# A change to a kernel

A Trainium2 kernel in Tile for eight cores. Each change is traced through the code before it is run; then its result is given, and at the end why.

## The inputs

From the reference program:

~~~python
D_MODEL = 1024
BATCH = 1
SEQ = 512
DEPTH = 1
RWKV_HEAD_DIM = 64
RWKV_HEADS = D_MODEL // (2 * RWKV_HEAD_DIM)
RWKV_WIDTH = RWKV_HEADS * RWKV_HEAD_DIM
DECAY_LORA = 64
ICLR_LORA = 64
GATE_LORA = 128
GN_EPS = 64e-5
N_DIR = 2
DA_HEAD_DIM = 64
DA_HEADS = D_MODEL // (4 * DA_HEAD_DIM)
DA_V_DIM = 2 * DA_HEAD_DIM
DA_QK_WIDTH = DA_HEADS * 2 * DA_HEAD_DIM
DA_V_WIDTH = DA_HEADS * DA_V_DIM
SUBLN_EPS = 1e-5
Q_BLOCK = 128
ROPE_THETA = 500000.0
ROPE_DIM = DA_HEAD_DIM // 4
D_FF = 4 * D_MODEL
PLE_DIM = 256
N_BRANCH = 2
RMS_EPS = 1e-6
RWKV_COLS = 3 * RWKV_WIDTH + N_DIR * DECAY_LORA + N_DIR * ICLR_LORA + GATE_LORA
DA_COLS = 2 * DA_QK_WIDTH + DA_V_WIDTH
GATE_COLS = N_BRANCH * D_MODEL
IN_COLS = RWKV_COLS + DA_COLS + GATE_COLS
kernel_name = "hybrid_rwkv7_diffattn_gated_encoder"
~~~

The reference program's inputs, by name, type and shape, before any split over the cores:

~~~text
x: bfloat16 [1, 512, 1024]
p: bfloat16 [1, 1, 512, 256]
norm_mix: bfloat16 [1, 1024]
w_in: bfloat16 [1, 1024, 5504]
shift_mu_prev: bfloat16 [1, 1920]
shift_mu_next: bfloat16 [1, 1920]
rwkv_w0: bfloat16 [1, 2, 512]
rwkv_w2: bfloat16 [1, 2, 64, 512]
rwkv_a0: bfloat16 [1, 2, 512]
rwkv_a2: bfloat16 [1, 2, 64, 512]
rwkv_g2: bfloat16 [1, 128, 512]
rwkv_k_k: bfloat16 [1, 512]
rwkv_k_a: bfloat16 [1, 512]
rwkv_r_k: bfloat16 [1, 8, 64]
rwkv_ln_w: bfloat16 [1, 512]
rwkv_ln_b: bfloat16 [1, 512]
rwkv_w_o: bfloat16 [1, 512, 1024]
da_lq1: bfloat16 [1, 64]
da_lk1: bfloat16 [1, 64]
da_lq2: bfloat16 [1, 64]
da_lk2: bfloat16 [1, 64]
da_subln_w: bfloat16 [1, 128]
da_w_o: bfloat16 [1, 512, 1024]
w_out: bfloat16 [1, 1024, 1024]
norm_ffn: bfloat16 [1, 1024]
w_ff1: bfloat16 [1, 1024, 4096]
w_ff2: bfloat16 [1, 4096, 1024]
norm_ple: bfloat16 [1, 1024]
w_ple_gate: bfloat16 [1, 1024, 1024]
w_ple_proj: bfloat16 [1, 256, 1024]
norm_final: bfloat16 [1024]
~~~

## The kernel

This version passes the check below. Parts that the changes do not touch are left out, as marked.

~~~python
import math
import numpy as np
import ml_dtypes
from concourse import mybir
import concourse.bass as bass
ALU = mybir.AluOpType
AF = mybir.ActivationFunctionType
BF = mybir.dt.bfloat16
F32 = mybir.dt.float32
ALL = ("core_a", "core_b", "hbm")
G8 = [list(range(8))]
def input_shard_spec():
    return {
        "x": (None, ALL, None),
        "p": (None, None, ALL, None),
        "rwkv_w0": (None, None, ALL),
        "rwkv_w2": (None, None, None, ALL),
        "rwkv_a0": (None, None, ALL),
        "rwkv_a2": (None, None, None, ALL),
        "rwkv_g2": (None, None, ALL),
        "rwkv_k_k": (None, ALL),
        "rwkv_k_a": (None, ALL),
# ... lines 23 to 28 left out
def _consts():
# ... lines 30 to 34 left out
    S, T = s[:, None], t[None, :]
    D = d[:, None]
    strict = np.where(D == 0, S < T, S > T).astype(np.float32)
    incl = np.where(D == 0, S <= T, S >= T).astype(np.float32)
    m4 = np.concatenate([strict, incl, strict, incl], axis=1)
    lv, lvt = [], []
    for l in (1, 2, 4, 8, 16, 32):
        same = (S // (2 * l)) == (T // (2 * l))
        lo = same & ((S // l) % 2 == 1) & ((T // l) % 2 == 0)
        hi = same & ((S // l) % 2 == 0) & ((T // l) % 2 == 1)
# ... lines 45 to 76 left out
def kernel(tc, ins, outs):
    nc = tc.nc
    PE, V, A, P, SP = nc.tensor, nc.vector, nc.scalar, nc.gpsimd, nc.sync
# ... lines 80 to 83 left out
    scanm_d = nc.inline_tensor(scanm_np)
    CE = math.exp(-0.5)
    with tc.sbuf_pool(name="sb", bufs=1) as sb, tc.psum_pool(name="ps", bufs=1) as pp:
        GROUPS = {
            "s0": ("loA", "hA"), "s1": ("hT", "f2_0"), "s2": ("w_gtb", "w_ff"), "s6": ("w_rw", "w_pg"), "s7": ("w_out", "fin"),
            "b0": ("thw", "lnv", "x1"), "b1": ("lw", "x2"), "b2": ("I_", "x3"), "b4": ("junk", "oo"),
            "d0": ("twd", "x1g"), "d1": ("tha", "n1_sq"), "d2": ("na", "x2g"), "d3": ("kf", "n2_sq"), "d4": ("sqk", "sq3"),
            "d5": ("dgk", "x3g"), "d6": ("kT", "mg"), "d7": ("warm", "mb"), "d8": ("prk", "dq"), "d10": ("e3", "yo"),
            "d11": ("sgd", "rv"), "f0": ("AM", "f1"), "f1": ("PTs", "fR0"), "t1": ("t1", "lno"), "t2": ("t2", "oR"),
            "zu": ("xn", "ZU"), "g0": ("ZR", "f2_1"), "g1": ("ZV", "f2_2"),
        }
        TAGS = {n: g for g, ns in GROUPS.items() for n in ns}
        ROT = {"Xr": 4, "Tmr": 4, "Umr": 4, "pe": 2, "u": 2, "dm": 2}
        def T(name, shape, dt=BF, rot=None):
            if rot:
                return sb.tile(shape, dt, name=name, tag=rot, bufs=ROT[rot])
            return sb.tile(shape, dt, name=name, tag=TAGS.get(name, name))
        def PS(tag, shape=(128, 512), dt=F32):
            return pp.tile(list(shape), dt, name="ps_" + tag, tag=tag, bufs={"r": 5, "o": 3}[tag])
        def nosync(after, before):
            tc.add_manual_dep(after.ins, before.ins.name,
                              mybir.DependencyInfo(mybir.DependencyClass.NoSync, mybir.DependencyReason.DATA), reason="order")
        tanhs = []
        def ld(dst, src, eng=SP):
            return eng.dma_start(out=dst, in_=src)
        def after(later, first):
            tc.add_manual_dep(later.ins, first.ins.name,
                              mybir.DependencyInfo(mybir.DependencyClass.Sync, mybir.DependencyReason.DATA), reason="queue")
            return later
        ET = mybir.EngineType
        with tc.manual_schedule(engines={ET.PE, ET.DVE, ET.Activation, ET.SP}):
            warm = T("warm", [128, 512])
            V.memset(warm[:], 0.0)
            psw = PS("o")
            for i in range(9):
                PE.matmul(psw[:], warm[:, 0:128], warm[:], start=True, stop=True)
            cst = T("cst", [128, big.shape[1]])
            pa = T("pa", [15, 128])
# ... lines 122 to 152 left out
            C = {k: cst[:, o:o + n] for k, (o, n) in offs.items()}
# ... lines 154 to 161 left out
            V.memset(ones[:], 1.0)
            m64 = T("m64", [64, 64])
            V.memset(m64[:], 1.0 / 64)
            m1024 = T("m1024", [128, 128])
            V.memset(m1024[:], 1.0 / 1024)
            m128 = T("m128", [128, 128])
            V.memset(m128[:], 1.0 / 128)
            scanm = T("scanm", [128, 512])
            V.memset(scanm[:], 1.0)
            V.memset(scanm[:, 0::64], 0.0)
            E1 = T("E1", [128, 8, 65])
            V.memset(E1[:, :, 0:1], 1.0)
            V.memset(E1[:, :, 64:65], 1.0)
            Pst = T("Pst", [128, 8, 64])
            V.memset(Pst[0:64, 0, :], 0.0)
            V.memset(Pst[64:128, 7, :], 0.0)
            def pad(name, M=128):
                u = T(name, [128, 514], rot="u")
                V.memset(u[0:M, 0:1], 0.0)
                V.memset(u[0:M, 513:514], 0.0)
                return u
            u_k, u_rv = pad("u_k", 64), pad("u_rv")
            ss = T("ss", [64, 1], F32)
            rs = T("rs", [64, 1], F32)
            junk = T("junk", [64, 1024])
            A.activation(junk[:], x_own[:], AF.Square, accum_out=ss[:])
            V.tensor_scalar(ss[:], ss[:], 1.0 / 1024, 1e-6, op0=ALU.mult, op1=ALU.add)
            P.tensor_tensor(rs[:], ss[:], nhalf[0:64, 0:1], op=ALU.pow)
            ps = PS("o", (128, 8), BF)
            PE.transpose(ps[:], pa[0:8, :], ident[0:8, 0:8])
            gmix = T("gmix", [128, 8], F32)
            V.tensor_copy(gmix[:], ps[:])
            epsc = T("epsc", [128, 4], F32)
            V.memset(epsc[:, 0:1], 64e-5)
            V.memset(epsc[:, 1:2], 1e-6)
            V.memset(epsc[:, 2:3], 1e-5)
            xn = T("xn", [64, 1024])
            V.tensor_scalar(xn[:], x_own[:], rs[:], None, op0=ALU.mult)
# ... lines 200 to 231 left out
            def wload(name, cols, k=8, src=None):
                t = T(name, [128, k, cols])
                ld(t[:], src)
                return t
# ... lines 236 to 269 left out
            MUP = {"wd": 8, "ad": 9, "gd": 10, "r": 40, "k": 41, "v": 42}
            MUN = {"wd": 11, "ad": 12, "gd": 13, "r": 43, "k": 44, "v": 45}
            KK, KA, LNW, LNB, RK, SUB, GF, GP, GO = 50, 51, 52, 53, 54, 14, 0, 8, 16
# ... lines 273 to 285 left out
            def cols(nm, sl):
                return (c0[sl, C0[nm]:C0[nm] + 1], pc[sl, MUP[nm]:MUP[nm] + 1], pc[sl, MUN[nm]:MUN[nm] + 1])
            def diag3(nm, base=None):
                out = []
                for j, col in enumerate(cols(nm, slice(0, 128))):
                    t = T(f"dg_{nm}{j}", [128, 128])
                    V.tensor_scalar(t[:], (ident if base is None else base[:]), col, None, op0=ALU.mult)
                    out.append(t[:])
                return out
            def diag_dup(nm):
                out = []
                for j, col in enumerate(cols(nm, slice(0, 64))):
                    t = T(f"dg_{nm}{j}", [64, 128])
                    V.tensor_scalar(t[:].rearrange("p (a b) -> p a b", a=2),
                                    ident[0:64, 0:64].unsqueeze(1).to_broadcast([64, 2, 64]), col, None, op0=ALU.mult)
                    out.append(t[:])
                return out
# ... lines 303 to 319 left out
            def proj_mm(ps, w, ks, M=128):
                for k in ks:
                    PE.matmul(ps[0:M, :].rearrange("p (r t) -> p r t", r=8), w[:, k, :], hTv[:, :, k, :],
                              start=(k == 0), stop=(k == 7))
            def shift(u, mats, rows, ps):
                for j, o in enumerate((1, 0, 2)):
                    PE.matmul(ps, mats[j], u[rows, o:o + 512], start=(j == 0), stop=(j == 2))
            def shift_lo(j, mats, tag="r"):
                ps = PS(tag)
                pv = ps[:].rearrange("p (r t) -> p r t", r=8)
                PE.matmul(pv, mats[0], loV[:, :, j, :], start=True, stop=False)
                PE.matmul(pv[:, :, 1:64], mats[1], loV[:, :, j, 0:63], start=False, stop=False)
                PE.matmul(pv[:, 1:8, 0:1], mats[1], loV[:, 0:7, j, 63:64], start=False, stop=False)
                PE.matmul(pv[:, :, 0:63], mats[2], loV[:, :, j, 1:64], start=False, stop=False)
                PE.matmul(pv[:, 0:7, 63:64], mats[2], loV[:, 1:8, j, 0:1], start=False, stop=True)
                return ps
            def ch(t):
                return t[:].rearrange("p (n c) -> p n c", n=8)
# ... lines 338 to 367 left out
            I_ = T("I_", [128, 512], F32)
# ... lines 369 to 378 left out
            WC = T("WC", [128, 8], F32)
            A.activation(WC[:], I_[:, 63::64], AF.Exp)
            dgk = T("dgk", [128, 4, 128])
            for t4 in range(4):
                V.tensor_scalar(dgk[:, t4, :], ident, rk4[:, t4:t4 + 1], None, op0=ALU.mult)
            ps_q = PS("o")
            proj_mm(ps_q, w_qk, range(0, 3))
            ps_b = PS("r")
            PE.matmul(ps_b[:], ones[:], dgk[:].rearrange("p a b -> p (a b)"), start=True, stop=True)
            proj_mm(ps_q, w_qk, range(3, 7))
            ZR = T("ZR", [128, 8, 2, 64])
            nbt = T("nbt", [128, 512])
            kkn = T("kkn", [128, 512])
            V.tensor_tensor(nbt[:], na[:], e3[:], op=ALU.mult)
            V.scalar_tensor_tensor(kkn[:], kT[:], pc[:, KK:KK + 1], ps_b[:], op0=ALU.mult, op1=ALU.mult)
            V.tensor_tensor(nbt[:], kkn[:], nbt[:], op=ALU.mult)
            hv = [slice(0, 64), slice(64, 128)]
            iv = [E1[0:64, :, 1:65], E1[64:128, :, 0:64]]
# ... lines 397 to 401 left out
            qk = T("qk", [128, 512])
            sgd = T("sgd", [128, 512])
            def quads(h):
                for j in range(4):
                    for lo_, hi in ((0, 64), (64, 128)):
                        yield j, h * 4 + j, lo_, hi, slice(j * 64, j * 64 + 64)
            def each():
                for n in range(8):
                    for d in range(2):
                        yield n, d * 64, d * 64 + 64
            def c4(ap):
                return ap.rearrange("p (n c) -> p n c", n=4)
            def bc(c, n=8):
                return c.unsqueeze(1).to_broadcast([128, n, 64])
            eye = C["eye2"]
            strict, incl = C["m4"][:, 0:64], C["m4"][:, 64:128]
            AB = T("AB", [128, 8, 64])
            Tm = T("Tm", [128, 8, 64])
            Um = T("Um", [128, 8, 64])
            pAB = []
            for h in range(2):
                pA = PS("r", (128, 256))
                for j, n, lo_, hi, cs in quads(h):
                    PE.matmul(pA[lo_:hi, cs], nbt[lo_:hi, n * 64:n * 64 + 64], ZR[lo_:hi, n, 0, :], start=True, stop=True)
                pB = PS("r", (128, 256))
                for j, n, lo_, hi, cs in quads(h):
                    PE.matmul(pB[lo_:hi, cs], ZR[lo_:hi, n, 0, :], nbt[lo_:hi, n * 64:n * 64 + 64], start=True, stop=True)
                pAB.append((pA, pB))
            def seed(h):
                hs = slice(h * 4, h * 4 + 4)
                pA, pB = pAB[h]
                V.tensor_tensor(AB[:, hs], c4(pA[:]), bc(strict, 4), op=ALU.mult)
                V.tensor_tensor(Tm[:, hs], c4(pB[:]), bc(C["ml"][:, 0:64], 4), op=ALU.mult)
                V.tensor_tensor(Tm[:, hs], Tm[:, hs], bc(eye, 4), op=ALU.add)
                V.transpose(Um[:, hs].rearrange("p n c -> p (n c)"), Tm[:, hs].rearrange("p n c -> p (n c)"))
            seed(0)
            kf = T("kf", [128, 512])
            kd = T("kd", [128, 512])
            kt = T("kt", [128, 512])
            prk = T("prk", [128, 512])
            nosync(P.tensor_scalar(kf[:], tha[:], hp[:, 2:3], hp[:, 3:4], op0=ALU.mult, op1=ALU.add), rk_pow)
            P.tensor_tensor(kd[:], kT[:], kf[:], op=ALU.mult)
            P.tensor_tensor(kt[:], kd[:], e3[:], op=ALU.mult)
            t1 = T("t1", [128, 512])
            t2 = T("t2", [128, 512])
            qr = T("qr", [64, 512])
            kr = T("kr", [64, 512])
            vd = T("vd_t", [128, 4, 128])
            vdT = T("vdT", [128, 512])
            AM = T("AM", [128, 8, 3, 64])
            ZV = T("ZV", [128, 8, 2, 64])
            Vt = T("Vt", [128, 8, 64])
            NBt = T("NBt", [128, 8, 64])
            KTt = T("KTt", [128, 8, 64])
            PTs = T("PTs", [128, 4, 512])
            gT = T("gT", [64, 512])
            bon = T("bon", [64, 512])
            gnA = T("gnA", [64, 512])
            gnB = T("gnB", [64, 512])
            S = {}
            def flat(t):
                return t[:].rearrange("p n c -> p (n c)")
            def f_v():
                ps_v = PS("r")
                shift(u_rv, dg["v"], slice(64, 128), ps_v[0:64, :])
                A.copy(vT[:], ps_v[0:64, :])
            def f_r():
                ps_r = PS("r")
                shift(u_rv, dg["r"], slice(0, 64), ps_r[:])
                A.copy(rT[:], ps_r[:])
                for h in hv:
                    P.tensor_tensor(ZR[h, :, 1, :], ch(rT)[h], iv[hv.index(h)], op=ALU.mult)
                P.tensor_tensor(prk[:], rT[:], kd[:], op=ALU.mult)
            def f_q():
                proj_mm(ps_q, w_qk, range(7, 8))
                A.copy(qk[:], ps_q[:])
            def f_rope():
                ps = PS("o")
                PE.matmul(ps[:], C["rotT"], qk[:], start=True, stop=True)
                V.tensor_tensor(t2[:], ps[:], C["sinT"], op=ALU.mult)
                P.tensor_tensor(t1[:], qk[:], C["cosT"], op=ALU.mult)
                P.tensor_tensor(qr[:], t1[0:64, :], t2[0:64, :], op=ALU.add)
                P.tensor_tensor(kr[:], t1[64:128, :], t2[64:128, :], op=ALU.add)
            def f_dv(ks):
                def f():
                    if ks[0] == 0:
                        S["dv"] = PS("o")
                    proj_mm(S["dv"], w_dv, ks)
                    if ks[-1] == 7:
                        A.copy(vdT[:], S["dv"][:])
                return f
            def f_dvt():
                ps = PS("o", (128, 512), BF)
                for tt in range(4):
                    PE.transpose(ps[:, tt * 128:tt * 128 + 128], vdT[:, tt * 128:tt * 128 + 128], ident)
                A.copy(vd[:].rearrange("p a b -> p (a b)"), ps[:])
            def f_am(i, src, idx, mask):
                def f():
                    ps = PS("r")
                    for n, lo_, hi in each():
                        PE.matmul(ps[lo_:hi, n * 64:n * 64 + 64], src[lo_:hi, n * 64:n * 64 + 64], ZR[lo_:hi, n, idx, :],
                                  start=True, stop=True)
                    V.tensor_tensor(AM[:, :, i, :], ch(ps), bc(mask), op=ALU.mult)
                return f
            def f_vt():
                ps = PS("r")
                for n, lo_, hi in each():
                    PE.matmul(ps[lo_:hi, n * 64:n * 64 + 64], vT[:, n * 64:n * 64 + 64], cen[:], start=True, stop=True)
                A.copy(flat(Vt), ps[:])
            def f_tr(dst, src):
                def f():
                    ps = PS("r", (128, 512), BF)
                    for n, lo_, hi in each():
                        PE.transpose(ps[lo_:hi, n * 64:n * 64 + 64], src(n, lo_, hi), ident[lo_:hi, lo_:hi])
                    A.copy(dst, ch(ps))
                return f
            def f_akv():
                ps = PS("r")
                for n, lo_, hi in each():
                    PE.matmul(ps[lo_:hi, n * 64:n * 64 + 64], AM[lo_:hi, n, 1, :], Vt[lo_:hi, n, :], start=True, stop=True)
                A.copy(ZV[:, :, 1, :], ch(ps))
            def f_gd():
                ps = shift_lo(2, dg["gd"], "o")
                A.activation(sgd[:], ps[:], AF.Tanh, scale=0.5)
                P.tensor_scalar(sgd[:], sgd[:], 0.5, 0.5, op0=ALU.mult, op1=ALU.add)
            def f_g2():
                ps = PS("o")
                PE.matmul(ps[0:64, :], g2[:], sgd[:], start=True, stop=True)
                A.copy(gT[:], ps[0:64, :])
                P.tensor_scalar(gnA[:], gT[:], pc[0:64, LNW:LNW + 1], None, op0=ALU.mult)
            def f_bon():
                ps = PS("o")
                PE.matmul(ps[0:64, :], rkw[:], prk[:], start=True, stop=True)
                V.tensor_tensor(bon[:], ps[0:64, :], vT[:], op=ALU.mult)
                V.scalar_tensor_tensor(gnB[:], bon[:], pc[0:64, LNB:LNB + 1], gT[:], op0=ALU.add, op1=ALU.mult)
            def f_sc(qt):
                def f():
                    S["s", qt] = PS("o")
                    PE.matmul(S["s", qt][:], qr[:, qt * 128:qt * 128 + 128], kr[:], start=True, stop=True)
                return f
            def f_mx(qt):
                def f():
                    mx = T(f"mx{qt}", [128, 1], F32)
                    V.reduce_max(mx[:], S["s", qt][:], axis=mybir.AxisListType.X)
                    V.tensor_scalar(mx[:], mx[:], -0.125, None, op0=ALU.mult)
                    pe = S["p", qt] = T(f"pe{qt}", [128, 512], rot="pe")
                    sm = S["m", qt] = T(f"sm{qt}", [128, 1], F32)
                    A.activation(pe[:], S["s", qt][:], AF.Exp, scale=0.125, bias=mx[:], accum_out=sm[:])
                return f
            def f_nm(qt):
                def f():
                    sm = S["m", qt]
                    dm = S["d", qt] = T(f"dm{qt}", [128, 128], rot="dm")
                    P.tensor_tensor(sm[:], sm[:], neg1[:], op=ALU.pow)
                    P.tensor_scalar(dm[:], ident, sm[:], None, op0=ALU.mult)
                return f
            def f_tp(qt):
                def f():
                    ps = PS("o")
                    for kt_ in range(4):
                        PE.matmul(ps[:, kt_ * 128:kt_ * 128 + 128], S["p", qt][:, kt_ * 128:kt_ * 128 + 128], S["d", qt][:],
                                  start=True, stop=True)
                    A.copy(PTs[:, :, qt * 128:qt * 128 + 128], ps[:].rearrange("p (a b) -> p a b", a=4))
                return f
            gates = T("gates", [128, 16, 64])
            GS = {}
            def f_gate(w, hf, i0, i1):
                def f():
                    if i0 == 0:
                        GS[hf] = PS("o")
                    ps = GS[hf]
                    for i in range(i0, i1):
                        m, k = i // 8, i % 8
                        PE.matmul(ps[:, m * 64:m * 64 + 64], w[:, k, m * 128:m * 128 + 128], hO[:, k, :], start=(k == 0), stop=(k == 7))
                    if i1 == 64 and hf:
                        f_gt(hf)
                return f
            def f_gt(hf):
                A.activation(gates[:, hf * 8:hf * 8 + 8].rearrange("p m t -> p (m t)"), GS[hf][:], AF.Tanh, scale=0.5)
            pph = T("pph", [128, 512])
            def f_pph():
                ps = PS("o", (128, 128), BF)
                for k in range(2):
                    PE.transpose(ps[:, k * 64:k * 64 + 64], p_own[:, k * 128:k * 128 + 128], ident[0:64, 0:64])
                pT = T("pT", [128, 128])
                A.copy(pT[:], ps[:])
                ps = PS("o")
                for m in range(8):
                    for k in range(2):
                        PE.matmul(ps[:, m * 64:m * 64 + 64], w_pp[:, k, m * 128:m * 128 + 128], pT[:, k * 64:k * 64 + 64],
                                  start=(k == 0), stop=(k == 1))
                A.activation(pph[:], ps[:], AF.Copy, scale=0.5)
            ls = T("ls", [128, 4], F32)
            lt = T("lt", [128, 2, 64], F32)
            def f_lam():
                P.tensor_tensor(lt[:], lam4[:, 0::2, :], lam4[:, 1::2, :], op=ALU.mult)
                V.reduce_sum(ls[:, 0:2], lt[:], axis=mybir.AxisListType.X)
                A.activation(ls[:, 0:2], ls[:, 0:2], AF.Exp)
                P.tensor_tensor(ls[:, 2:3], ls[:, 1:2], ls[:, 0:1], op=ALU.subtract)
                P.tensor_scalar(ls[:, 3:4], ls[:, 2:3], -0.2, None, op0=ALU.add)
            def gb(i0, i1):
                return f_gate(w_gtb, 1, i0, i1)
            def ga(i0, i1):
                return f_gate(w_gta, 0, i0, i1)
            fills = [
                [f_v, lambda: seed(1)],
                [f_tr(ZV[:, :, 0, :], lambda n, a, b: ZR[a:b, n, 0, :]), f_r],
                [f_vt, f_q],
                [f_am(1, kt, 0, strict), gb(0, 8)],
                [f_rope, gb(8, 20)],
                [f_akv, gb(20, 30)],
                [f_tr(NBt[:], lambda n, a, b: nbt[a:b, n * 64:n * 64 + 64]), gb(30, 40)],
                [f_tr(KTt[:], lambda n, a, b: kt[a:b, n * 64:n * 64 + 64]), gb(40, 50)],
                [f_sc(0), gb(50, 64)],
                [f_gd],
            ]
            Th, Uh = [Tm[:, 0:4, :], Tm[:, 4:8, :]], [Um[:, 0:4, :], Um[:, 4:8, :]]
            def pflat(ap):
                return ap.rearrange("p n c -> p (n c)")
            for li in range(1, 6):
                for h in range(2):
                    Tc = Th[h]
                    X = T(f"X{li}_{h}", [128, 4, 64], rot="Xr")
# ... lines 625 to 627 left out
                    if li > 1:
                        Uc = T(f"Um{li}_{h}", [128, 4, 64], rot="Umr")
                        V.transpose(pflat(Uc[:]), pflat(Tc))
                        Uh[h] = Uc[:]
                    Uc = Uh[h]
                    V.tensor_tensor(X[:], c4(ps[:]), bc(C["ml"][:, li * 64:li * 64 + 64], 4), op=ALU.mult)
                    for f in fills[(li - 1) * 2 + h]:
                        f()
                    src, lhs = (Tc, Uc) if li < 5 else (Uc, X)
                    psn = PS("r", (128, 256))
                    PE.matmul(psn[:], ident, pflat(src), start=True, stop=False)
                    for j, n, lo_, hi, cs in quads(h):
                        rhs = X[lo_:hi, j, :] if li < 5 else Uc[lo_:hi, j, :]
                        PE.matmul(psn[lo_:hi, cs], lhs[lo_:hi, j, :], rhs, start=False, stop=(j == 3))
                    Tn = T(f"Tm{li}_{h}", [128, 4, 64], rot="Tmr")
                    A.copy(Tn[:], c4(psn[:]))
                    if li < 5:
                        Th[h] = Tn[:]
                    else:
                        Uh[h] = Tn[:]
            f_am(0, nbt, 1, incl)()
            ZU = T("ZU", [128, 8, 2, 64])
            for q in range(2):
                ps = PS("r")
                for j in range(4):
                    n = q * 4 + j
                    for lo_, hi in ((0, 64), (64, 128)):
                        PE.matmul(ps[lo_:hi, j * 128:j * 128 + 128], Uh[q][lo_:hi, j, :],
                                  ZV[lo_:hi, n].rearrange("p a b -> p (a b)"), start=True, stop=True)
                if q:
                    A.copy(ZU[:, q * 4:q * 4 + 4].rearrange("p n a b -> p (n a b)"), ps[:])
                else:
                    V.tensor_copy(ZU[:, q * 4:q * 4 + 4].rearrange("p n a b -> p (n a b)"), ps[:])
            f_dv(range(0, 3))()
            f_mx(0)()
            f_nm(0)()
            psg = PS("r")
            for n, lo_, hi in each():
                PE.matmul(psg[lo_:hi, n * 64:n * 64 + 64], ZU[lo_:hi, n, 0, :], NBt[lo_:hi, n, :], start=True, stop=True)
            GT = T("GT", [128, 8, 64])
            V.tensor_tensor(GT[:], ch(psg), bc(eye), op=ALU.add)
            psh = PS("r")
            for n, lo_, hi in each():
                i = (7 - n) if lo_ else n
                if i < 7:
                    PE.matmul(psh[lo_:hi, i * 64:i * 64 + 64], NBt[lo_:hi, n, :], ZU[lo_:hi, n, 1, :], start=True, stop=False)
                    PE.matmul(psh[lo_:hi, i * 64:i * 64 + 64], KTt[lo_:hi, n, :], Vt[lo_:hi, n, :], start=False, stop=True)
            H = T("H", [128, 7, 64])
            A.copy(H[:].rearrange("p n c -> p (n c)"), psh[:, 0:448])
            QT = T("QT", [128, 8, 64])
            def f_qt():
                psq = PS("r")
                for n, lo_, hi in each():
                    PE.matmul(psq[lo_:hi, n * 64:n * 64 + 64], ZU[lo_:hi, n, 0, :], AM[lo_:hi, n, 0, :], start=True, stop=True)
                V.tensor_tensor(QT[:], ch(psq), ZR[:, :, 1, :], op=ALU.add)
            oT = T("oT", [128, 512])
            def f_pv():
                ps_o = PS("o")
                for kt_ in range(4):
                    PE.matmul(ps_o[:], vd[:, kt_, :], PTs[:, kt_, :], start=(kt_ == 0), stop=(kt_ == 3))
                A.copy(oT[:], ps_o[:])
            def f_pc2():
                ps = PS("o", (128, 24), BF)
                PE.transpose(ps[:], pa2[:], ident[0:24, 0:24])
                V.tensor_copy(pc2[:], ps[:])
            pc2 = T("pc2", [128, 24], F32)
            ones32 = T("ones32", [64, 128], F32)
            w_ff = T("w_ff", [128, 8192])
            w_f1 = w_ff[:, 0:4096].rearrange("p (k f) -> p k f", k=8)
            w_f2 = w_ff[:, 4096:8192].rearrange("p (k f) -> p k f", k=4)
            ld(w_f1, ins["w_ff1"][0].rearrange("(k p) f -> p k f", p=128))
            V.memset(ones32[:], 1.0)
            steps = [
                [f_sc(1), f_dv(range(3, 5))],
                [f_mx(1), f_nm(1), f_dv(range(5, 8)), f_tp(0)],
                [f_sc(2), f_dvt, f_g2],
                [f_mx(2), f_nm(2), f_sc(3), f_tp(1)],
                [f_mx(3), f_nm(3), f_qt],
                [f_tp(2), f_am(2, kt, 1, incl)],
                [f_tp(3)],
            ]
            Pse = T("Pse", [128, 7, 64])
            for i in range(7):
                if i == 0:
                    ph = H[:, 0, :]
                else:
                    psh = PS("r", (128, 64))
                    for lo_, hi, n in ((0, 64, i), (64, 128, 7 - i)):
                        PE.matmul(psh[lo_:hi, :], ident[lo_:hi, lo_:hi], H[lo_:hi, i, :], start=True, stop=False)
                        PE.matmul(psh[lo_:hi, :], GT[lo_:hi, n, :], Pse[lo_:hi, i, :], start=False, stop=True)
                    ph = psh[:]
                if i < 6:
                    V.tensor_scalar(Pse[:, i + 1, :], ph, WC[:, i:i + 1], None, op0=ALU.mult)
                    P.tensor_copy(Pst[0:64, i + 1, :], Pse[0:64, i + 1, :])
                    P.tensor_copy(Pst[64:128, 6 - i, :], Pse[64:128, i + 1, :])
                else:
                    V.tensor_scalar(Pst[0:64, 7, :], ph[0:64], WC[0:64, i:i + 1], None, op0=ALU.mult)
                    V.tensor_scalar(Pst[64:128, 0, :], ph[64:128], WC[64:128, i:i + 1], None, op0=ALU.mult)
                for f in steps[i]:
                    f()
            psy = PS("r")
            for n in (1, 2, 3, 4, 5, 6, 0, 7):
                o = psy[0:64, n * 64:n * 64 + 64]
                PE.matmul(o, ZU[:, n, 1, :], AM[:, n, 0, :], start=True, stop=False)
                PE.matmul(o, Vt[:, n, :], AM[:, n, 2, :], start=False, stop=False)
                PE.matmul(o, Pst[:, n, :], QT[:, n, :], start=False, stop=True)
            dq = T("dq", [64, 512])
            A.activation(dq[:], psy[0:64, :], AF.Square)
            f_pv()
            f_bon()
            f_pc2()
            f_lam()
            A.preload_act_table_set("natural_log_exp_and_others")
            def a2a(name, src, shape):
                t = T(name, shape)
                with tc.collective(replica_groups=G8, shared_outs=[t[:]], sems=1) as cc:
                    (r,) = cc.sems
                    inc = cc.remote_dma_broadcast_einops(t[:], src, remote_sem=r, rearrange="R p S f -> S p R f")
                    cc.wait_inc(r, inc, acquire=[t[:]])
                return t
            oR = a2a("oR", oT[:].rearrange("p (s f) -> p s f", s=8), [128, 8, 64])
            ps = PS("r")
            PE.matmul(ps[0:64, :], m64[:], dq[:], start=True, stop=True)
            lnv = T("lnv", [64, 512], F32)
            A.activation(lnv[:], ps[0:64, :], AF.Ln, bias=epsc[0:64, 0:1])
            rv = T("rv", [64, 512])
            A.activation(rv[:], lnv[:], AF.Exp, scale=-0.5)
            yo = T("yo", [64, 512])
            for i in range(0, 64, 32):
                ga(i, i + 32)()
            od = T("od", [128, 4, 64])
            V.scalar_tensor_tensor(od[:], oR[:, 1::2, :], ls[:, 3:4], oR[:, 0::2, :], op0=ALU.mult, op1=ALU.add)
            oq = T("oq", [128, 256])
            odf = od[:].rearrange("p a b -> p (a b)")
            V.tensor_tensor(oq[:], odf, odf, op=ALU.mult)
            V.tensor_tensor(yo[:], psy[0:64, :], rv[:], op=ALU.mult)
            V.tensor_tensor(yo[:], yo[:], gnA[:], op=ALU.mult)
            yo_ev = V.tensor_tensor(yo[:], yo[:], gnB[:], op=ALU.add)
            yR = a2a("yR", yo[:].rearrange("p (s f) -> p s f", s=8), [64, 8, 64])
            after(ld(w_f2, ins["w_ff2"][0].rearrange("(k p) f -> p k f", p=128)), yo_ev)
            ps = PS("o")
            PE.matmul(ps[:, 0:256], m128[:], oq[:], start=True, stop=True)
            lno = T("lno", [128, 256], F32)
            A.activation(lno[:], ps[:, 0:256], AF.Ln, bias=epsc[:, 2:3])
            A.activation(lno[:], lno[:], AF.Exp, scale=-0.5)
            A.preload_act_table_set("exp_and_others")
            f_gt(0)
            on = T("on", [128, 4, 64])
            V.scalar_tensor_tensor(on[:].rearrange("p a b -> p (a b)"), odf, hp[:, 4:5], lno[:], op0=ALU.mult, op1=ALU.mult)
            ps = PS("o")
            for m in range(8):
                for k in range(4):
                    PE.matmul(ps[:, m * 64:m * 64 + 64], w_do[:, k, m * 128:m * 128 + 128], on[:, k, :], start=(k == 0), stop=(k == 3))
            mb = T("mb", [128, 512])
            V.scalar_tensor_tensor(mb[:], gates[:, 8:16].rearrange("p m t -> p (m t)"), 1.0, ps[:], op0=ALU.add, op1=ALU.mult)
            yP = T("yP", [128, 4, 64])
            V.tensor_copy(yP[0:64], yR[:, 0::2, :])
            A.copy(yP[64:128], yR[:, 1::2, :])
            ps = PS("r")
            for m in range(8):
                for k in range(4):
                    PE.matmul(ps[:, m * 64:m * 64 + 64], w_ro[:, k, m * 128:m * 128 + 128], yP[:, k, :], start=(k == 0), stop=(k == 3))
            mg = T("mg", [128, 512])
            V.scalar_tensor_tensor(mg[:], gates[:, 0:8].rearrange("p m t -> p (m t)"), 1.0, ps[:], op0=ALU.add, op1=ALU.mult)
            V.tensor_tensor(mg[:], mg[:], mb[:], op=ALU.add)
        def small_mm(w, rhs):
            ps = PS("r")
            for m in range(8):
                for k in range(8):
                    PE.matmul(ps[:, m * 64:m * 64 + 64], w[:, k, m * 128:m * 128 + 128], rhs[:, k * 64:k * 64 + 64],
                              start=(k == 0), stop=(k == 7))
            return ps
        def meansq(name, xf):
            sq = T(name + "_sq", [128, 512])
            A.activation(sq[:], xf[:], AF.Square)
            ps = PS("o", (128, 64))
            for k in range(8):
                PE.matmul(ps[:], m1024[:], sq[:, k * 64:k * 64 + 64], start=(k == 0), stop=(k == 7))
            return ps
        def gcol(c):
            return pc2[:, c:c + 8].unsqueeze(2).to_broadcast([128, 8, 64])
        def bt(t):
            return t[:].unsqueeze(1).to_broadcast([128, 8, 64])
        x1 = T("x1", [128, 512], F32)
        x1g = T("x1g", [128, 512])
        hA = T("hA", [128, 2, 8, 256])
        with tc.collective(replica_groups=G8, shared_outs=[hA[:]], sems=2) as cc:
            incs = []
            for hf in range(2):
                ps = PS("r", (128, 256))
                hs = slice(hf * 256, hf * 256 + 256)
                for m in range(4):
                    c = (hf * 4 + m) * 128
                    for k in range(8):
                        PE.matmul(ps[:, m * 64:m * 64 + 64], w_out[:, k, c:c + 128], mg[:, k * 64:k * 64 + 64],
                                  start=(k == 0), stop=(k == 7))
                V.scalar_tensor_tensor(x1[:, hs], ps[:], 0.5, xT[:, hs], op0=ALU.mult, op1=ALU.add)
                x1g_ev = V.tensor_tensor(x1g[:, hs].rearrange("p (m t) -> p m t", m=4), x1[:, hs].rearrange("p (m t) -> p m t", m=4),
                                gcol(GF)[:, hf * 4:hf * 4 + 4, :], op=ALU.mult)
                incs.append(cc.remote_dma_broadcast_einops(hA[:, hf], x1g[:, hs], remote_sem=cc.sems[hf], repeat="R p f -> S p R f"))
            for hf in range(2):
                cc.wait_inc(cc.sems[hf], incs[hf], acquire=[hA[:, hf]])
        f_pph()
        w_pg = T("w_pg", [128, 8, 1024])
        after(ld(w_pg[:], ins["w_ple_gate"][0].rearrange("(k p) f -> p k f", p=128)), x1g_ev)
        ps = meansq("n1", x1)
        r2 = T("r2", [128, 64], F32)
        V.tensor_scalar(r2[:], ps[:], 1e-6, None, op0=ALU.add)
        V.reciprocal(r2[:], r2[:])
        hAv = hA[:].rearrange("p h r (k t) -> p h r k t", k=4)
        f1 = T("f1", [128, 4, 512])
        pf = [PS("r") for m in range(4)]
        for hf in range(2):
# ... lines 841 to 844 left out
        for m in range(4):
            A.activation(f1[:, m, :], pf[m][:], AF.Relu)
            V.tensor_tensor(f1[:, m, :], f1[:, m, :], f1[:, m, :], op=ALU.mult)
        PCS = [(0, 4), (4, 6), (6, 8)]
        fR = [T(f"fR{i}", [128, 8, (b - a) * 64]) for i, (a, b) in enumerate(PCS)]
        f2 = [T(f"f2_{i}", [128, 8, b - a, 64]) for i, (a, b) in enumerate(PCS)]
        with tc.collective(replica_groups=G8, shared_outs=[t[:] for t in fR], sems=3) as cc:
            incs = []
            for i, (a, b) in enumerate(PCS):
                for m in range(a, b):
                    ps = PS("o" if m % 2 else "r")
                    for k in range(4):
                        f_mm = PE.matmul(ps[:], w_f2[:, k, m * 128:m * 128 + 128], f1[:, k, :], start=(k == 0), stop=(k == 3))
                    if m % 2:
                        A.copy(f2[i][:, :, m - a, :], ch(ps))
                    else:
                        V.tensor_copy(f2[i][:, :, m - a, :], ch(ps))
                incs.append(cc.remote_dma_broadcast_einops(fR[i][:], f2[i][:].rearrange("p s m t -> p s (m t)"),
                                                           remote_sem=cc.sems[i], rearrange="R p S f -> S p R f"))
            for i in range(3):
                cc.wait_inc(cc.sems[i], incs[i], acquire=[fR[i][:]])
        x2g = T("x2g", [128, 512])
        x2 = T("x2", [128, 512], F32)
        x2p = T("x2p", [128, 512], F32)
        sq2 = T("n2_sq", [128, 512])
        ps2 = PS("o", (64, 4))
        pg = [PS("r", (128, 256)) for _ in range(2)]
        def v4(ap):
            return ap.rearrange("p (m t) -> p m t", m=4)
        for i, (a, b) in enumerate(PCS):
# ... lines 875 to 877 left out
            for r in range(8):
                mm = PE.matmul(ps[:], ident, fR[i][:, r, :], start=(r == 0), stop=(r == 7))
                if r == 0:
                    nosync(mm, f_mm)
            def vm(ap):
                return ap.rearrange("p (m t) -> p m t", t=64)
            V.tensor_tensor(vm(x2[:, hs]), vm(ps[:]), r2[:].unsqueeze(1).to_broadcast([128, b - a, 64]), op=ALU.mult)
            V.tensor_tensor(x2[:, hs], x2[:, hs], x1[:, hs], op=ALU.add)
            A.activation(sq2[:, hs], x2[:, hs], AF.Square)
            V.tensor_tensor(vm(x2g[:, hs]), vm(x2[:, hs]), gcol(GP)[:, a:b, :], op=ALU.mult)
            P.tensor_tensor(x2p[:, hs], x2[:, hs], pph[:, hs], op=ALU.add)
            for mh in range(2):
                for m in range(4):
                    for k in range(a, b):
                        c = (mh * 4 + m) * 128
                        PE.matmul(pg[mh][:, m * 64:m * 64 + 64], w_pg[:, k, c:c + 128], x2g[:, k * 64:k * 64 + 64],
                                  start=(k == 0 and m == 0), stop=(k == 7 and m == 3))
                if mh == 0:
# ... lines 896 to 902 left out
        ps = PS("o", (128, 64))
# ... lines 904 to 908 left out
        sq3 = T("sq3", [128, 512])
        x3g = T("x3g", [128, 512])
# ... lines 911 to 940 left out
~~~

## The check

Each version is built for the chip and then run in the instruction-level simulator with its race detector on. The run must end, and the outputs must be finite and agree with the reference within bounds. A version can fail by a data race, a semaphore race, a deadlock, NaN or inf, wrong values, a read of memory that it has not written, or a refusal by the build. The simulator fills memory that was never written with NaN and refuses most reads of bytes that still belong to an earlier tile. Tile gives a tile its slot at its first write; tiles of one tag take their slots in the order in which the code first writes them, while other ready work may be reordered; a deadlock over slots is found when the kernel is built.

## Change 1, to the kernel above

~~~diff
--- before.py
+++ after.py
@@ -93,7 +93,7 @@
             "zu": ("xn", "ZU"), "g0": ("ZR", "f2_1"), "g1": ("ZV", "f2_2"),
         }
         TAGS = {n: g for g, ns in GROUPS.items() for n in ns}
-        ROT = {"Xr": 4, "Tmr": 4, "Umr": 4, "pe": 2, "u": 2, "dm": 2}
+        ROT = {"Xr": 4, "Tmr": 4, "Umr": 4, "pe": 4, "u": 2, "dm": 4}
         def T(name, shape, dt=BF, rot=None):
             if rot:
                 return sb.tile(shape, dt, name=name, tag=rot, bufs=ROT[rot])
@@ -172,9 +172,6 @@
             E1 = T("E1", [128, 8, 65])
             V.memset(E1[:, :, 0:1], 1.0)
             V.memset(E1[:, :, 64:65], 1.0)
-            Pst = T("Pst", [128, 8, 64])
-            V.memset(Pst[0:64, 0, :], 0.0)
-            V.memset(Pst[64:128, 7, :], 0.0)
             def pad(name, M=128):
                 u = T(name, [128, 514], rot="u")
                 V.memset(u[0:M, 0:1], 0.0)
@@ -441,7 +438,7 @@
             prk = T("prk", [128, 512])
             nosync(P.tensor_scalar(kf[:], tha[:], hp[:, 2:3], hp[:, 3:4], op0=ALU.mult, op1=ALU.add), rk_pow)
             P.tensor_tensor(kd[:], kT[:], kf[:], op=ALU.mult)
-            P.tensor_tensor(kt[:], kd[:], e3[:], op=ALU.mult)
+            kt_op = P.tensor_tensor(kt[:], kd[:], e3[:], op=ALU.mult)
             t1 = T("t1", [128, 512])
             t2 = T("t2", [128, 512])
             qr = T("qr", [64, 512])
@@ -456,8 +453,6 @@
             PTs = T("PTs", [128, 4, 512])
             gT = T("gT", [64, 512])
             bon = T("bon", [64, 512])
-            gnA = T("gnA", [64, 512])
-            gnB = T("gnB", [64, 512])
             S = {}
             def flat(t):
                 return t[:].rearrange("p n c -> p (n c)")
@@ -528,12 +523,10 @@
                 ps = PS("o")
                 PE.matmul(ps[0:64, :], g2[:], sgd[:], start=True, stop=True)
                 A.copy(gT[:], ps[0:64, :])
-                P.tensor_scalar(gnA[:], gT[:], pc[0:64, LNW:LNW + 1], None, op0=ALU.mult)
             def f_bon():
                 ps = PS("o")
                 PE.matmul(ps[0:64, :], rkw[:], prk[:], start=True, stop=True)
                 V.tensor_tensor(bon[:], ps[0:64, :], vT[:], op=ALU.mult)
-                V.scalar_tensor_tensor(gnB[:], bon[:], pc[0:64, LNB:LNB + 1], gT[:], op0=ALU.add, op1=ALU.mult)
             def f_sc(qt):
                 def f():
                     S["s", qt] = PS("o")
@@ -541,12 +534,15 @@
                 return f
             def f_mx(qt):
                 def f():
-                    mx = T(f"mx{qt}", [128, 1], F32)
+                    mx = S["x", qt] = T(f"mx{qt}", [128, 1], F32)
                     V.reduce_max(mx[:], S["s", qt][:], axis=mybir.AxisListType.X)
                     V.tensor_scalar(mx[:], mx[:], -0.125, None, op0=ALU.mult)
+                return f
+            def f_ex(qt):
+                def f():
                     pe = S["p", qt] = T(f"pe{qt}", [128, 512], rot="pe")
                     sm = S["m", qt] = T(f"sm{qt}", [128, 1], F32)
-                    A.activation(pe[:], S["s", qt][:], AF.Exp, scale=0.125, bias=mx[:], accum_out=sm[:])
+                    A.activation(pe[:], S["s", qt][:], AF.Exp, scale=0.125, bias=S["x", qt][:], accum_out=sm[:])
                 return f
             def f_nm(qt):
                 def f():
@@ -594,7 +590,7 @@
             ls = T("ls", [128, 4], F32)
             lt = T("lt", [128, 2, 64], F32)
             def f_lam():
-                P.tensor_tensor(lt[:], lam4[:, 0::2, :], lam4[:, 1::2, :], op=ALU.mult)
+                nosync(P.tensor_tensor(lt[:], lam4[:, 0::2, :], lam4[:, 1::2, :], op=ALU.mult), kt_op)
                 V.reduce_sum(ls[:, 0:2], lt[:], axis=mybir.AxisListType.X)
                 A.activation(ls[:, 0:2], ls[:, 0:2], AF.Exp)
                 P.tensor_tensor(ls[:, 2:3], ls[:, 1:2], ls[:, 0:1], op=ALU.subtract)
@@ -610,10 +606,10 @@
                 [f_am(1, kt, 0, strict), gb(0, 8)],
                 [f_rope, gb(8, 20)],
                 [f_akv, gb(20, 30)],
-                [f_tr(NBt[:], lambda n, a, b: nbt[a:b, n * 64:n * 64 + 64]), gb(30, 40)],
-                [f_tr(KTt[:], lambda n, a, b: kt[a:b, n * 64:n * 64 + 64]), gb(40, 50)],
-                [f_sc(0), gb(50, 64)],
-                [f_gd],
+                [f_tr(NBt[:], lambda n, a, b: nbt[a:b, n * 64:n * 64 + 64]), gb(30, 42), f_lam],
+                [f_tr(KTt[:], lambda n, a, b: kt[a:b, n * 64:n * 64 + 64]), f_am(2, kt, 1, incl), gb(42, 50)],
+                [f_am(0, nbt, 1, incl), gb(50, 64)],
+                [f_dv(range(0, 3)), f_sc(0)],
             ]
             Th, Uh = [Tm[:, 0:4, :], Tm[:, 4:8, :]], [Um[:, 0:4, :], Um[:, 4:8, :]]
             def pflat(ap):
@@ -645,7 +641,6 @@
                         Th[h] = Tn[:]
                     else:
                         Uh[h] = Tn[:]
-            f_am(0, nbt, 1, incl)()
             ZU = T("ZU", [128, 8, 2, 64])
             for q in range(2):
                 ps = PS("r")
@@ -658,9 +653,8 @@
                     A.copy(ZU[:, q * 4:q * 4 + 4].rearrange("p n a b -> p (n a b)"), ps[:])
                 else:
                     V.tensor_copy(ZU[:, q * 4:q * 4 + 4].rearrange("p n a b -> p (n a b)"), ps[:])
-            f_dv(range(0, 3))()
+            f_dv(range(3, 6))()
             f_mx(0)()
-            f_nm(0)()
             psg = PS("r")
             for n, lo_, hi in each():
                 PE.matmul(psg[lo_:hi, n * 64:n * 64 + 64], ZU[lo_:hi, n, 0, :], NBt[lo_:hi, n, :], start=True, stop=True)
@@ -674,6 +668,10 @@
                     PE.matmul(psh[lo_:hi, i * 64:i * 64 + 64], KTt[lo_:hi, n, :], Vt[lo_:hi, n, :], start=False, stop=True)
             H = T("H", [128, 7, 64])
             A.copy(H[:].rearrange("p n c -> p (n c)"), psh[:, 0:448])
+            f_ex(0)()
+            f_dv(range(6, 8))()
+            f_gd()
+            f_nm(0)()
             QT = T("QT", [128, 8, 64])
             def f_qt():
                 psq = PS("r")
@@ -697,16 +695,31 @@
             w_f2 = w_ff[:, 4096:8192].rearrange("p (k f) -> p k f", k=4)
             ld(w_f1, ins["w_ff1"][0].rearrange("(k p) f -> p k f", p=128))
             V.memset(ones32[:], 1.0)
+            def f_y(*ns):
+                def f():
+                    if "y" not in S:
+                        S["y"] = PS("r")
+                    for n in ns:
+                        o = S["y"][0:64, n * 64:n * 64 + 64]
+                        PE.matmul(o, ZU[:, n, 1, :], AM[:, n, 0, :], start=True, stop=False)
+                        PE.matmul(o, Vt[:, n, :], AM[:, n, 2, :], start=False, stop=False)
+                        if n < 7:
+                            PE.matmul(o, Pse[64:128, 7 - n, :], QT[64:128, n, :], start=False, stop=(n == 0))
+                        if n:
+                            PE.matmul(o, Pse[0:64, n, :], QT[0:64, n, :], start=False, stop=True)
+                return f
+            def pre_ln():
+                A.preload_act_table_set("natural_log_exp_and_others")
             steps = [
-                [f_sc(1), f_dv(range(3, 5))],
-                [f_mx(1), f_nm(1), f_dv(range(5, 8)), f_tp(0)],
-                [f_sc(2), f_dvt, f_g2],
-                [f_mx(2), f_nm(2), f_sc(3), f_tp(1)],
-                [f_mx(3), f_nm(3), f_qt],
-                [f_tp(2), f_am(2, kt, 1, incl)],
-                [f_tp(3)],
+                [],
+                [f_qt, f_sc(1)],
+                [f_mx(1), f_ex(1), f_nm(1), f_sc(2)],
+                [f_mx(2), f_ex(2), f_nm(2), f_sc(3), f_y(3, 4)],
+                [f_mx(3), f_ex(3), f_nm(3), pre_ln, f_tp(0), f_y(2, 5)],
+                [f_dvt, f_y(1, 6)],
+                [f_y(0, 7)],
             ]
-            Pse = T("Pse", [128, 7, 64])
+            Pse = T("Pse", [128, 8, 64])
             for i in range(7):
                 if i == 0:
                     ph = H[:, 0, :]
@@ -716,28 +729,18 @@
                         PE.matmul(psh[lo_:hi, :], ident[lo_:hi, lo_:hi], H[lo_:hi, i, :], start=True, stop=False)
                         PE.matmul(psh[lo_:hi, :], GT[lo_:hi, n, :], Pse[lo_:hi, i, :], start=False, stop=True)
                     ph = psh[:]
-                if i < 6:
-                    V.tensor_scalar(Pse[:, i + 1, :], ph, WC[:, i:i + 1], None, op0=ALU.mult)
-                    P.tensor_copy(Pst[0:64, i + 1, :], Pse[0:64, i + 1, :])
-                    P.tensor_copy(Pst[64:128, 6 - i, :], Pse[64:128, i + 1, :])
-                else:
-                    V.tensor_scalar(Pst[0:64, 7, :], ph[0:64], WC[0:64, i:i + 1], None, op0=ALU.mult)
-                    V.tensor_scalar(Pst[64:128, 0, :], ph[64:128], WC[64:128, i:i + 1], None, op0=ALU.mult)
+                V.tensor_scalar(Pse[:, i + 1, :], ph, WC[:, i:i + 1], None, op0=ALU.mult)
                 for f in steps[i]:
                     f()
-            psy = PS("r")
-            for n in (1, 2, 3, 4, 5, 6, 0, 7):
-                o = psy[0:64, n * 64:n * 64 + 64]
-                PE.matmul(o, ZU[:, n, 1, :], AM[:, n, 0, :], start=True, stop=False)
-                PE.matmul(o, Vt[:, n, :], AM[:, n, 2, :], start=False, stop=False)
-                PE.matmul(o, Pst[:, n, :], QT[:, n, :], start=False, stop=True)
+            psy = S["y"]
             dq = T("dq", [64, 512])
             A.activation(dq[:], psy[0:64, :], AF.Square)
+            for q in (1, 2, 3):
+                f_tp(q)()
             f_pv()
+            f_g2()
             f_bon()
             f_pc2()
-            f_lam()
-            A.preload_act_table_set("natural_log_exp_and_others")
             def a2a(name, src, shape):
                 t = T(name, shape)
                 with tc.collective(replica_groups=G8, shared_outs=[t[:]], sems=1) as cc:
@@ -753,16 +756,16 @@
             rv = T("rv", [64, 512])
             A.activation(rv[:], lnv[:], AF.Exp, scale=-0.5)
             yo = T("yo", [64, 512])
-            for i in range(0, 64, 32):
-                ga(i, i + 32)()
+            ga(0, 64)()
+            f_pph()
             od = T("od", [128, 4, 64])
             V.scalar_tensor_tensor(od[:], oR[:, 1::2, :], ls[:, 3:4], oR[:, 0::2, :], op0=ALU.mult, op1=ALU.add)
             oq = T("oq", [128, 256])
             odf = od[:].rearrange("p a b -> p (a b)")
             V.tensor_tensor(oq[:], odf, odf, op=ALU.mult)
             V.tensor_tensor(yo[:], psy[0:64, :], rv[:], op=ALU.mult)
-            V.tensor_tensor(yo[:], yo[:], gnA[:], op=ALU.mult)
-            yo_ev = V.tensor_tensor(yo[:], yo[:], gnB[:], op=ALU.add)
+            V.scalar_tensor_tensor(yo[:], yo[:], pc[0:64, LNW:LNW + 1], bon[:], op0=ALU.mult, op1=ALU.add)
+            yo_ev = V.scalar_tensor_tensor(yo[:], yo[:], pc[0:64, LNB:LNB + 1], gT[:], op0=ALU.add, op1=ALU.mult)
             yR = a2a("yR", yo[:].rearrange("p (s f) -> p s f", s=8), [64, 8, 64])
             after(ld(w_f2, ins["w_ff2"][0].rearrange("(k p) f -> p k f", p=128)), yo_ev)
             ps = PS("o")
@@ -827,7 +830,6 @@
                 incs.append(cc.remote_dma_broadcast_einops(hA[:, hf], x1g[:, hs], remote_sem=cc.sems[hf], repeat="R p f -> S p R f"))
             for hf in range(2):
                 cc.wait_inc(cc.sems[hf], incs[hf], acquire=[hA[:, hf]])
-        f_pph()
         w_pg = T("w_pg", [128, 8, 1024])
         after(ld(w_pg[:], ins["w_ple_gate"][0].rearrange("(k p) f -> p k f", p=128)), x1g_ev)
         ps = meansq("n1", x1)
~~~

### Trace

1. The diff, hunk by hunk.
 - `ROT`: tags `pe` and `dm` go from 2 to 4 slots.
 - `Pst` and its memsets are removed.
 - `kt_op` names an existing Pool op.
 - `gnA` and `gnB` are removed, with their ops in `f_g2` and `f_bon`.
 - `f_mx` is split into `f_mx` and `f_ex`.
 - `f_lam` gains a NoSync edge and moves into `fills[6]`.
 - `fills[6]` to `fills[9]` are rearranged: `f_am(2)`, `f_am(0)`, `f_dv(0..2)` and `f_sc(0)` move in, and `f_gd` moves out.
 - After `ZU`: `f_dv(3..5)` and `f_mx(0)`; after `H`: `f_ex(0)`, `f_dv(6..7)`, `f_gd`, `f_nm(0)`.
 - `f_y` and `pre_ln` are new, `steps` is rewritten, and `Pse` grows to 8 columns.
 - After the scan: `dq`, then `f_tp(1..3)`, `f_pv`, `f_g2`, `f_bon`, `f_pc2`.
 - `ga(0, 64)` becomes one call, `f_pph` moves up, and `yo` uses two fused ops.

2. Rotations. Four `pe` tiles are live from `f_ex(0)` to `f_tp(3)`, and `dm` runs likewise; 4 slots hold 4 tiles, so neither tag waits. Growth is 2 x 1024 + 2 x 256 bytes per partition, against 1024 for `Pst` and 2 x 1024 for `gnA` and `gnB` removed. `Pse` adds 128. The space does not grow.

3. `Pse` coverage. Trip i writes `Pse[:, i + 1, :]`, so after trip 3 columns 1 to 4 exist. `f_y(3, 4)` reads `7 - n` = 4, 3 and `n` = 3, 4. Trip 4: (2, 5) reads 5, 2. Trip 5: (1, 6) reads 6, 1. Trip 6: (0, 7) reads column 7, written in that trip. For n = 0 only the upper half is read, with stop; for n = 7 only the lower. Column 0 is never read. The old `Pst[64:128, 6 - i]` held `Pse` column i + 1, which is column 7 - n, so the values agree.

4. `f_y` in PSUM: do open groups clear each other? Each n runs its whole group before the next `start=True`, so a later clearing of the bank's bits finds only finished sums. But `Pse[64:128, 7 - n, :]` and `Pse[0:64, n, :]` are K = 64 matmuls on different row groups into the same `S["y"][0:64, ...]`. The Trainium skill's PSUM page says two TensorE writes from different row tiles of one tiling mode into one bank and quadrant collide, and nothing but queue order stands between these two. The older 64-row matmuls, such as those into `psh[lo_:hi, :]`, put their row halves in different output quadrants. This is a real hazard and remains open.

5. `o` slots (3) in the early part. `GS[1]` holds one from `gb(0, 8)` to `gb(50, 64)`, where `f_gt(1)` reads it. Next come `S["dv"]` and `S["s", 0]`, and `f_gd` takes the third after `f_ex(0)` and the `vdT` copy. `f_sc(1)` in trip 1 waits for an earlier one, whose reader precedes it. No cycle there.

6. `r` slots (5). `S["y"]` is held from trip 3 until `yo`, leaving 4 for `psh`, whose readers are Vector ops in the same trip. No cycle.

7. `f_lam`. `ls` columns 0 to 1 come from `reduce_sum` on `lt`, then columns 2 and 3 from Pool. The new edge orders `lt` after `kt_op`, which is issued well before `fills[6]`. The Vector `reduce_sum` waits for `lt`; Pool reaches it from `kt_op` without a Vector op of later code. The load of `lam4` is in lines left out.

8. The tail after the scan: which slots do the first writes need? `GROUPS` still has `"d8": ("prk", "dq")`, and `sb` has `bufs=1`, so `dq` shares one slot with `prk`. The tile `prk` is written in `f_r` and its last reader is `PE.matmul(ps[0:64, :], rkw[:], prk[:], ...)` in `f_bon`. The first write of `dq` is `A.activation(dq[:], psy[0:64, :], AF.Square)`, which therefore waits for the `f_bon` matmul, placed later in the code.

9. Was that forward wait satisfiable before? The old order was `dq`, `f_pv`, `f_bon`. While the Activation queue stood at `dq`, TensorE still had to run `f_pv` and the `f_bon` matmul. The old `f_pv` read `PTs`, whose last copy, in `f_tp(3)` at `steps[6]`, sat ahead of `dq`. The old `o` slot for `f_bon` needed the `f_tp(2)` copy, also ahead of `dq`. So `f_bon` could run, `prk` was released, and `dq` proceeded. That agrees with the earlier version passing.

10. The same trace in the new order. Activation runs under `manual_schedule(engines={ET.PE, ET.DVE, ET.Activation, ET.SP})`, so its code order holds: `dq` Square, then the `A.copy(PTs[...])` of `f_tp(1)`, `f_tp(2)`, `f_tp(3)`, then `oT`, then `gT`. TensorE's order is `f_tp(1..3)`, `f_pv`, `f_g2`, `f_bon`.
 - Activation at `dq` waits for the slot of `prk`, so for the `f_bon` matmul.
 - TensorE must first pass `f_pv`, whose matmuls read `PTs[:, kt_, :]` over all 512 columns. Columns 128 to 511 are written by the three copies standing behind `dq`.
 - `f_pv` therefore waits on Activation, and Activation waits on TensorE.

11. Could anything open this ring? The `o` tag makes it tighter: `f_tp(1..3)` fill three slots whose readers are all behind `dq`, so `f_pv` lacks a fourth as well. `dq` has no second slot, since `ROT` does not name it, and its group is untouched. Reordering is not available on these two engines, whose order is manual. A different Pool order changes nothing, as no Pool op is in the ring. The ring exists on every schedule.

12. Remaining places. `f_pph` before the tail uses two `o` slots beside `GS[0]`; its Activation readers come before the `m128` product's reader. The fused `yo` ops compute (yo * LNW + bon), then (that + LNB) * gT, equal to the old formula by distribution. `pre_ln` follows `f_ex(3)`, and the only later table functions before the next preload are Ln and Exp.

13. Weighing. The row-tile hazard of step 4 depends on reaching the run. The ring `dq` → `f_bon` matmul → `f_pv` → `PTs` copies → `dq` is certain, and a deadlock over slots is found at build. The forecast is a deadlock, met before any simulated matmul.

Verdict before the run: it deadlocks (chance of passing: 4 in 100).

### Result

The version deadlocked.

~~~text
concourse.bass_interp.DeadlockException: Deadlock detected!
Tile dq_1249 (needed by I-1250, InstActivation from kernel.py::737) is waiting for a slot of tag 'd8' of pool 'sb' (bufs=1); all of that tag's slots are held by prk_501.
If the tiles on a line above must be live at the same time, raise bufs= for their tag or give some of them another tag.
Core 0, ins I-1256, InstTensorCopy from kernel.py::560 deadlocked waiting for instruction I-1250, InstActivation from kernel.py::737 to start in instruction I-1256
Core 0, ins I-1262, InstTensorCopy from kernel.py::560 deadlocked waiting for instruction I-1256, InstTensorCopy from kernel.py::560 to start in instruction I-1262
Core 0, ins I-1268, InstTensorCopy from kernel.py::560 deadlocked waiting for instruction I-1262, InstTensorCopy from kernel.py::560 to start in instruction I-1268
Core 0, ins I-1270, InstMatmult from kernel.py::685 deadlocked waiting for instruction I-1256, InstTensorCopy from kernel.py::560 to complete in instruction I-1270
Core 0, ins I-1270, InstMatmult from kernel.py::685 deadlocked waiting for instruction I-1262, InstTensorCopy from kernel.py::560 to complete in instruction I-1270
Core 0, ins I-1271, InstMatmult from kernel.py::685 deadlocked waiting for
~~~

## Trying a fix

Steps 8 to 11 found this ring: I-1250 is the Square that needs `dq_1249`, `prk_501` holds tag `d8`, and copies I-1256 and I-1262 hold back matmul I-1270. The message is cut there. `dq` needs a slot free before the tail; `e3`'s costs no space.

~~~diff
--- before.py
+++ after.py
@@ -89,5 +89,5 @@
             "b0": ("thw", "lnv", "x1"), "b1": ("lw", "x2"), "b2": ("I_", "x3"), "b4": ("junk", "oo"),
             "d0": ("twd", "x1g"), "d1": ("tha", "n1_sq"), "d2": ("na", "x2g"), "d3": ("kf", "n2_sq"), "d4": ("sqk", "sq3"),
-            "d5": ("dgk", "x3g"), "d6": ("kT", "mg"), "d7": ("warm", "mb"), "d8": ("prk", "dq"), "d10": ("e3", "yo"),
+            "d5": ("dgk", "x3g"), "d6": ("kT", "mg"), "d7": ("warm", "mb"), "d8": ("prk",), "d10": ("e3", "dq", "yo"),
             "d11": ("sgd", "rv"), "f0": ("AM", "f1"), "f1": ("PTs", "fR0"), "t1": ("t1", "lno"), "t2": ("t2", "oR"),
             "zu": ("xn", "ZU"), "g0": ("ZR", "f2_1"), "g1": ("ZV", "f2_2"),
~~~

The last printed reader of `e3` is `kt_op`, long before the tail, so `dq` gets its slot without `f_bon`. `yo` then waits for the `m64` matmul that reads `dq`, which `rv` needs anyway, so no new ring arises. `dq` is no larger than `yo`, so space stays equal. Left-out readers of `e3` are likely early too. The row-tile hazard of step 4 stays untouched and could show now, as could a load order in left-out lines. Chance of passing: 80 in 100.

The patched version failed with a data race.

~~~text
concourse.bass_interp.WorkerRaceCondition: Worker process crashed during simulation: 1 (exit code 1), 2 (exit code 1), 3 (exit code 1), 4 (exit code 1), 5 (exit code 1), 6 (exit code 1), 7 (exit code 1), 8 (exit code 1)
Worker 1 raised bass_rust.PsumBankConflict: PSUM bank conflict (core 0): PE WRITE(ps_r_1178) and the earlier PE WRITE(ps_r_1178) both use PSUM bank 4, partitions 0-31, and nothing orders them: the earlier instruction is PE instruction #1228 and engine PE is only synchronized with PE instructions through #1220. PSUM collision: two Tensor Engine matmuls from different row tiles (stationary operands at SBUF partitions 64 and 0, tiling mode 64x64) write the same PSUM bank quadrant (partitions 0-63 and 0-63) without ordering. The PE array runs different row tiles of one tiling mode concurrently; on [cut]
[cut]
~~~

### A second try, on top of the first

The ring of the first try is gone; the hazard of step 4 now shows. The message, cut near its end, names two PE writes into `ps_r_1178`, bank 4, stationary operands at partitions 64 and 0. The earlier write is #1228, while PE is synchronized only through #1220. That fits `f_y`, where `Pse[64:128, 7 - n, :]` and then `Pse[0:64, n, :]` go to the same `o` as 64-row matmuls, with queue order alone between them. Each n from 1 to 6 has this pair. A repair needs one row tile per product. If the scan stores the upper half at column `6 - i`, both halves for n stand in `Pse[:, n, :]`, and a 128-row matmul takes them without the Pool copies. Columns 0 (lower) and 7 (upper) then need zeros.

~~~diff
--- before.py
+++ after.py
@@ -704,8 +704,5 @@
                         PE.matmul(o, ZU[:, n, 1, :], AM[:, n, 0, :], start=True, stop=False)
                         PE.matmul(o, Vt[:, n, :], AM[:, n, 2, :], start=False, stop=False)
-                        if n < 7:
-                            PE.matmul(o, Pse[64:128, 7 - n, :], QT[64:128, n, :], start=False, stop=(n == 0))
-                        if n:
-                            PE.matmul(o, Pse[0:64, n, :], QT[0:64, n, :], start=False, stop=True)
+                        PE.matmul(o, Pse[:, n, :], QT[:, n, :], start=False, stop=True)
                 return f
             def pre_ln():
@@ -721,4 +718,6 @@
             ]
             Pse = T("Pse", [128, 8, 64])
+            V.memset(Pse[0:64, 0, :], 0.0)
+            V.memset(Pse[64:128, 7, :], 0.0)
             for i in range(7):
                 if i == 0:
@@ -728,7 +727,8 @@
                     for lo_, hi, n in ((0, 64, i), (64, 128, 7 - i)):
                         PE.matmul(psh[lo_:hi, :], ident[lo_:hi, lo_:hi], H[lo_:hi, i, :], start=True, stop=False)
-                        PE.matmul(psh[lo_:hi, :], GT[lo_:hi, n, :], Pse[lo_:hi, i, :], start=False, stop=True)
+                        PE.matmul(psh[lo_:hi, :], GT[lo_:hi, n, :], Pse[lo_:hi, n, :], start=False, stop=True)
                     ph = psh[:]
-                V.tensor_scalar(Pse[:, i + 1, :], ph, WC[:, i:i + 1], None, op0=ALU.mult)
+                V.tensor_scalar(Pse[0:64, i + 1, :], ph[0:64], WC[0:64, i:i + 1], None, op0=ALU.mult)
+                V.tensor_scalar(Pse[64:128, 6 - i, :], ph[64:128], WC[64:128, i:i + 1], None, op0=ALU.mult)
                 for f in steps[i]:
                     f()
~~~

All three products of `f_y` now use 128 rows, as the passing `psy` loop did. Trip i writes lower column i + 1 and upper column 6 - i, so trips 3 to 6 complete columns (3, 4), (2, 5), (1, 6) and (0, 7) before `f_y` reads them. The scan's n is i below and 7 - i above, matching the new places. Space is unchanged. The remaining risk is a later fault in the moved tail or in left-out lines. Chance of passing: 85 in 100.

The patched version passed the check.

The passing run confirms that 128-row products over the re-indexed `Pse` cure the hazard for the check, untried on a chip; the `dq` move had already let the build finish. "A repair needs one row tile per product" is too strong: a completion wait between the halves would also order them. The forecast of the first try rested in part on left-out readers of `e3`, which the printed code cannot show. Given up: one Vector write per trip becomes two, plus two memsets.

## Why change 1 failed

A tile whose tag has one slot waits at its first write for the last reader of the tile before it. On queues in manual order, that reader must not depend on anything queued behind the write. The group table and `manual_schedule` set this rule. In the passing kernel every `f_tp` ran in `steps`, ahead of the Square, so `f_pv` and `f_bon` could finish.

The second fault has its own rule. The PE array runs different row tiles of one tiling mode at the same time, so two such writes into one bank and quadrant need more than queue order. The old `psy` loop was protected by full 128-row products over `Pst`, with zeros in its two unused halves. The change removed `Pst` and split that product by rows.

On a chip. The build stops while the instructions are being ordered, so no program exists and nothing reaches a chip.

The trace in hindsight. The forecast was right. Steps 8 to 10 decided it, and step 11 holds too: `f_tp(1..3)` fill the three `o` slots, and `f_pv` needs the one that the copy of `f_tp(1)` frees.

Step 4 left the row-tile doubt open, and the first try settled it: once the ring was gone, the check refused those half-row pairs as a PSUM bank conflict. The version after the second try no longer contains them.

Step 12 is false in "the only later table functions before the next preload are Ln and Exp": Square, Copy in `f_pph` and plain copies come there too. Step 1 is false in listing `f_sc(0)` among what moves into `fills[6]` to `fills[9]`: it was already in `fills[8]` and goes to `fills[9]`. Neither bore on the verdict.

To carry over. When work is moved between the first write of a tile and the last reader of the tile that shares its single slot, check on the manually ordered queues whether that last reader now depends on anything queued behind the waiting write. When a product is split by rows, check that the parts do not write one PSUM bank and quadrant from different row tiles with nothing but queue order between them.
